# A change to a kernel

A Trainium2 kernel in raw Bass. Each change is traced through the code before it is run; then its result is given, and at the end why.

## The inputs

From the reference program:

~~~python
D_MODEL = 2048
BATCH = 1
SEQ = 256
DEPTH = 1
CHUNK = 64
SB_HEADS = 8
SB_HEAD_DIM = 128
SB_WIDTH = SB_HEADS * SB_HEAD_DIM
SB_QBLOCK = 128
HG_HEADS = 8
HG_KEY_DIM = 128
HG_VAL_DIM = 128
HG_WIDTH = HG_HEADS * HG_KEY_DIM
HG_VWIDTH = HG_HEADS * HG_VAL_DIM
RMS_EPS = 1e-6
PEER_HEADS = 8
PEER_HALF = 128
PEER_QDIM = 2 * PEER_HALF
N_KEYS = 128
N_EXPERTS = N_KEYS * N_KEYS
PEER_TOPK = 16
PEER_TOKBLOCK = 128
DEEPNORM_ALPHA = (2.0 * DEPTH) ** 0.25
DEEPNORM_BETA = (8.0 * DEPTH) ** -0.25
LN_EPS = 1e-5
IN_SIZES = (SB_WIDTH, SB_WIDTH, SB_WIDTH,
            HG_WIDTH, HG_WIDTH, HG_VWIDTH, HG_VWIDTH,
            D_MODEL, D_MODEL)
IN_OFFSETS = tuple(int(v) for v in np.cumsum(IN_SIZES)[:-1])
D_IN = int(sum(IN_SIZES))
kernel_name = "hybrid_sb_hgrn2_peer_deepnorm_block"
_drawn_inputs = setup_inputs
def setup_inputs(seed: int = 0) -> dict:
    key = jax.random.key(seed)
    ks = jax.random.split(key, 20)
    def nrm(k, shape, scale):
        return jax.random.normal(k, shape, jnp.float32) * scale
    L = DEPTH
    return {
        "x": nrm(ks[0], (BATCH, SEQ, D_MODEL), 1.0),
        "c": nrm(ks[1], (BATCH, D_MODEL), 1.0),
        "w_ada": nrm(ks[2], (L, D_MODEL, 6 * D_MODEL), 0.5 * D_MODEL ** -0.5),
        "b_ada": nrm(ks[3], (L, 6 * D_MODEL), 0.01),
        "w_in": nrm(ks[4], (L, D_MODEL, D_IN), D_MODEL ** -0.5),
        "hg_lb_logits": nrm(ks[5], (DEPTH + 1, HG_WIDTH), 0.1),
        "hg_norm_g": 1.0 + nrm(ks[6], (L, HG_VWIDTH), 0.02),
        "w_branch_a": nrm(ks[7], (L, SB_WIDTH, D_MODEL), SB_WIDTH ** -0.5),
        "w_branch_b": nrm(ks[8], (L, HG_VWIDTH, D_MODEL), HG_VWIDTH ** -0.5),
        "w_out": nrm(ks[9], (L, D_MODEL, D_MODEL), DEEPNORM_BETA * D_MODEL ** -0.5),
        "ln1_g": 1.0 + nrm(ks[10], (L, D_MODEL), 0.02),
        "ln1_b": nrm(ks[11], (L, D_MODEL), 0.02),
        "peer_wq": nrm(ks[12], (L, D_MODEL, PEER_HEADS * PEER_QDIM), D_MODEL ** -0.5),
        "peer_subkeys": nrm(ks[13], (L, PEER_HEADS, 2, N_KEYS, PEER_HALF), PEER_HALF ** -0.5),
        "peer_u": nrm(ks[14], (L, N_EXPERTS, D_MODEL), D_MODEL ** -0.5),
        "peer_v": nrm(ks[15], (L, N_EXPERTS, D_MODEL), DEEPNORM_BETA),
        "ln2_g": 1.0 + nrm(ks[16], (L, D_MODEL), 0.02),
        "ln2_b": nrm(ks[17], (L, D_MODEL), 0.02),
    }
def setup_inputs(seed=0):
    import zlib
    import numpy as np
    out = dict(_drawn_inputs(seed))
    spreads = {}
    factors = {'hg_norm_g': 3.181, 'ln2_g': 2.899, 'ln2_b': 2.826}
    for name, (base, spread) in spreads.items():
        noise = np.random.default_rng([zlib.crc32(name.encode()), seed]).standard_normal(out[name].shape)
        drawn = base * np.exp(spread * noise) if base else spread * noise
        out[name] = __import__('jax').numpy.asarray(drawn.astype(out[name].dtype))
    for name, factor in factors.items():
        out[name] = (out[name] * factor).astype(out[name].dtype)
    return out
~~~

## The kernel

This version passes the check below. Parts that the changes do not touch are left out, as marked.

~~~python
import math
from contextlib import ExitStack, contextmanager
import numpy as np
import concourse.bass as bass
from concourse import mybir
F32 = mybir.dt.float32
U32 = mybir.dt.uint32
ALU = mybir.AluOpType
ACT = mybir.ActivationFunctionType
AX_X = mybir.AxisListType.X
ds = bass.ds
P = 128
TOKENS = 256
BLOCKS = TOKENS // P
D_MODEL = 2048
KT = D_MODEL // P
HEADS = 8
HEAD_DIM = 128
COLS = 256
PAIRS = HEADS * HEAD_DIM // COLS
CHUNK = KT * COLS
BRANCH_KT = HEADS * HEAD_DIM // P
LEVELS = 7
ADA_COLS = 4096
# ... lines 25 to 29 left out
ALPHA = 2.0 ** 0.25
LN_EPS = 1e-5
# ... lines 32 to 39 stand in the diff
QUERY0 = OUT0 + D_MODEL // COLS
N_CHUNKS = QUERY0 + D_MODEL // COLS
C_IDENT = 0
C_ONES = C_IDENT + P
C_LATER = C_ONES + P
# ... lines 45 to 54 left out
    before = c[:, C_BEFORE:C_LEVELS].reshape(P, 3, P)
# ... lines 56 to 65 left out
class Steps:
    def __init__(self, engine, sem):
        self.engine, self.sem, self.base, self.n = engine, sem, 0, 0
    def step(self, instruction):
        instruction.then_inc(self.sem, 1)
        self.n += 1
    def settle(self):
        self.engine.wait_ge(*self.reached())
    def reached(self):
        return self.sem, self.base + self.n
    def link(self, instruction):
        self.step(instruction)
        self.settle()
    @contextmanager
    def loop(self, count, steps):
        before = self.base + self.n
        with self.engine.Fori(0, count) as i:
            self.base, self.n = i * steps + before, 0
# ... lines 84 to 90 stand in the diff
            return ctx.enter_context(nc.sbuf_tensor(name, shape, dt))
        def sem(name):
            return ctx.enter_context(nc.semaphore(name))
        from_one = []
        def sem1(name):
            from_one.append(sem(name))
            return from_one[-1]
# ... lines 98 to 103 stand in the diff
        ln_slot = [arena[:, c * CHUNK:(c + 1) * CHUNK].rearrange("p (a n) -> p a n", a=2) for c in (4, 6)]
        buf_a = sb("buf_a", [P, CHUNK])
        h_t = buf_a[:].rearrange("p (k t) -> p k t", k=KT)
# ... lines 107 to 112 stand in the diff
        gate1, shift2, scale2, gate2 = (mod_rows[:, n * D_MODEL:(n + 1) * D_MODEL] for n in range(4))
        row = D_MODEL
        u_slot = [arena[:, s * row:(s + 1) * row] for s in (4, 5, 6, 7)]
        v_slot = [arena[:, s * row:(s + 1) * row] for s in (8, 9, 10, 11)] + [shift2, scale2]\
            + [arena[:, s * row:(s + 1) * row] for s in (0, 1)]
        late_scores = gate1.rearrange("p (c n) -> p c n", c=2 * HEADS)
        cst = sb("cst", [P, C_END])
        ident, ones = cst[:, C_IDENT:C_ONES], cst[:, C_ONES:C_LATER]
        later = cst[:, C_LATER:C_BEFORE]
# ... lines 122 to 132 stand in the diff
        lb_max, lb_sum = small[:, 0:8], small[:, 8:16]
        sq_sum, rstd = small[:, 16:20], small[:, 20:24]
        ln_stats = [a.rearrange("p (a c) -> p a c", a=4) for a in (small[:, 24:48], small[:, 64:88])]
# ... lines 136 to 139 left out
        work = sb("work", [P, WORK])
        at = [0]
        def part(n):
# ... lines 143 to 150 stand in the diff
        a_log = part(768).rearrange("p (h s) -> p h s", h=2)
        a_w = part(768).rearrange("p (h s) -> p h s", h=2)
        at[0] = 0
        f_gate, f_key, f_log, f_cum, hq_t = (part(512) for _ in range(5))
# ... lines 155 to 163 left out
        pq_t = [part(512) for _ in range(2)]
# ... lines 165 to 178 left out
        late = pq_t[0][:, 0:256].rearrange("p (c n) -> p c n", c=2)
        act, gel, wgt = part(TOPK), part(TOPK), part(TOPK)
        diag = part(V_RING * P).rearrange("p (s n) -> p s n", s=V_RING)
# ... lines 182 to 196 stand in the diff
        s_hq, s_hv, s_eg, s_g, s_x3 = sem("hq_ready"), sem("hv_ready"), sem("g_exp"), sem1("g_ready"), sem("factors")
        s_lv, s_lvr, s_sc = sem("level_products"), sem("levels_read"), sem1("hgrn_scores")
        s_cr, s_crr, s_o, s_rs = sem("cross_products"), sem("cross_ready"), sem("o_products"), sem("rstd_ready")
        s_on, s_tr, s_bt = sem("o_normed"), sem("o_transposed"), sem1("hgrn_ready")
        s_ea, s_eb, s_a, s_am, s_bm = sem1("ga_exp"), sem1("gb_exp"), sem("branch_a"), sem1("a_merged"), sem1("b_merged")
        s_mm, s_row, s_mg = sem("mod_row_products"), sem1("mod_rows_ready"), sem1("merged_ready")
        s_xr, s_ln, s_sk = sem("x_rows_loaded"), [sem("ln1_loaded"), sem("ln2_loaded")], sem("subkeys_loaded")
        s_half, s_cen = sem("first_half_summed"), sem("rows_read")
        s_y, s_var, s_std, s_xn, s_fin = sem1("out_added"), sem("ln_var"), sem("ln_rstd"), sem("x_normed"), sem("rows_final")
# ... lines 206 to 211 left out
        u_used = [sem1(f"u{s}_used") for s in range(U_RING)]
        v_loaded = [sem(f"v{s}_loaded") for s in range(V_RING)]
        v_used = [sem1(f"v{s}_used") for s in range(V_RING)]
        s_gel, s_wgt, s_dg, s_out = sem("gelu_ready"), sem("weights_ready"), sem("diag_ready"), sem("out_stored")
        block = ctx.enter_context(nc.Block())
        halves = [slice(0, D_MODEL // 2), slice(D_MODEL // 2, D_MODEL)]
        def wait_alone(engine, sem, value):
# ... lines 219 to 225 stand in the diff
        F_END = tuple(n + m * 4 for n, m in zip(F_QUERY, (1, 1, 0, 0)))
# ... lines 227 to 248 stand in the diff
            sp.dma_start(xr, x_rows).then_inc(s_xr, 16)
            stream(2, OUT0, range(4), F_OUT)
            sp.wait_ge(s_mg, 1 + GATES)
            sp.dma_start(sk, subkeys_t).then_inc(s_sk, 16)
            stream(4, QUERY0, range(2), F_QUERY)
            for s in range(2):
                sp.wait_ge(used[s], 1 + F_END[s])
            sp.dma_start(ln_slot[1], ln_rows[2:4, :].partition_broadcast(P)).then_inc(s_ln[1], 16)
            for b in range(BLOCKS):
                for j, c in enumerate(halves):
                    sp.wait_ge(s_fin, 2 * b + j + 1)
                    sp.dma_start(out[b * P:(b + 1) * P, c], h2[:, b, c]).then_inc(s_out, 16)
            sp.wait_ge(s_out, 16 * 2 * BLOCKS)
        @block.gpsimd
# ... lines 263 to 277 stand in the diff
            pool.dma_start(ln_slot[0], ln_rows[0:2, :].partition_broadcast(P)).then_inc(s_ln[0], 16)
            def take(indices, ring_loaded, b, h, heads, n):
# ... lines 280 to 283 left out
                pool.tensor_copy(indices[:], expert[:, b, ds(h * TOPK, TOPK)]).then_inc(s_now, 1)
# ... lines 285 to 323 left out
            with pool.Fori(0, HEADS) as i:
                gather(1, i, i + HEADS)
        @block.scalar
# ... lines 327 to 355 stand in the diff
                run(f_gate, ps[:, 0, :], ACT.Exp, scale=-1.0).then_inc(s_ef, 1)
                act_e.wait_ge(s_f, i * 2 + 2)
                run(f_log, f_gate, ACT.Ln).then_inc(s_lf, 1)
                act_e.wait_ge(used[1], i + (1 + F_HGRN[1] + 1))
                run(hq_t, ps[:, 1, :], ACT.Copy).then_inc(s_hq, 1)
                act_e.wait_ge(s_d, i + 1)
                run(decay[:, 0:4], decay[:, 0:4], ACT.Exp).then_inc(s_x2, 1)
                run(decay[:, 4:8], decay[:, 4:8], ACT.Exp).then_inc(s_x2, 1)
                act_e.wait_ge(used[2], i + (1 + F_HGRN[2] + 1))
                run(hv_rows, ps[:, 2, :].rearrange("p (b n) -> p b n", b=2), ACT.Copy).then_inc(s_hv, 1)
                act_e.wait_ge(s_cr, i + 1)
                run(cross_t, ps[:, 2, 0:256].rearrange("p (h t) -> p h t", h=2), ACT.Copy).then_inc(s_crr, 1)
                act_e.wait_ge(s_o, i + 1)
# ... lines 369 to 375 stand in the diff
                run(g_exp, ps[:, 7, :], ACT.Exp, scale=-1.0).then_inc(s_eg, 1)
            with me.loop(GATES, 0) as i:
                act_e.wait_ge(used[0], i + (1 + F_GATE[0] + 1))
                act_e.wait_ge(s_am, 1 + i)
                run(ga_exp, ps[:, 0, :], ACT.Exp, scale=-1.0).then_inc(s_ea, 1)
# ... lines 381 to 389 stand in the diff
                run(ln_rstd[b], ln_log[b], ACT.Exp, scale=-0.5).then_inc(s_std, 1)
            for b in range(BLOCKS):
                rstd_of_ln(b, b + 1)
            for b in range(BLOCKS):
                for g in range(4):
                    act_e.wait_ge(s_h2p, b * 4 + g + 1)
# ... lines 396 to 440 left out
        LEVEL_BANKS = (3, 5, 0, 3)
        @block.tensor
        def _(pe):
            mm = nc.tensor.matmul
            def project_t(bank, slot, rhs, tiles=KT, first=0, halves=range(2)):
                for c in halves:
                    for k in range(tiles):
                        last = mm(ps[:, bank, c * TOKENS:(c + 1) * TOKENS], ring[slot][:, first + k, c * P:(c + 1) * P],
                                  rhs[:, k, :], start=(k == 0), stop=(k == tiles - 1))
                return last
            def project_rows(bank, slot, lhs, blocks=range(BLOCKS)):
                for b in blocks:
                    for k in range(KT):
# ... lines 454 to 496 stand in the diff
                project_t(0, 0, h_t).then_inc(used[0], 1)
                pe.wait_ge(loaded[1], i * 16 + (F_HGRN[1] + 1) * 16)
                project_t(1, 1, h_t).then_inc(used[1], 1)
                pe.wait_ge(loaded[2], i * 16 + (F_HGRN[2] + 1) * 16)
                project_rows(2, 2, h_t).then_inc(used[2], 1)
# ... lines 502 to 506 left out
                for m in range(4):
                    bank = LEVEL_BANKS[m]
# ... lines 509 to 529 left out
                project_t(7, 3, h_t, halves=[1]).then_inc(used[3], 1)
                pe.wait_ge(s_on, i + 1)
                for m in range(4):
# ... lines 533 to 540 stand in the diff
                project_t(0, 0, h_t).then_inc(used[0], 1)
                pe.wait_ge(loaded[1], i * 16 + (F_GATE[1] + 1) * 16)
                pe.wait_ge(s_eb, 1 + i)
                project_t(1, 1, h_t).then_inc(used[1], 1)
                pe.wait_ge(loaded[2], i * 16 + (F_GATE[2] + 1) * 16)
                pe.wait_ge(s_am, 1 + i)
# ... lines 547 to 561 stand in the diff
                    if b:
                        pe.wait_ge(s_h2t, (b - 1) * 4 + g + 1)
# ... lines 564 to 599 left out
            weigh_rows(1, 2 * HEADS - 1, skip=VECTOR_ROWS)
        @block.vector
# ... lines 602 to 610 stand in the diff
            dve.wait_ge(s_sig, 1)
            me.link(v.tensor_scalar(cond_sig, cond_sig, 1.0, None, ALU.add))
            me.link(v.reciprocal(cond_sig, cond_sig))
            me.link(v.tensor_tensor(cond, cond_in, cond_sig, ALU.mult))
            dve.wait_ge(s_sig, 2)
            me.link(v.tensor_tensor(lb_sum, logits[:, 0], logits[:, 1], ALU.add))
# ... lines 617 to 664 stand in the diff
                me.link(v.reciprocal(f_gate, f_gate))
                for h in range(2):
                    v.tensor_scalar(f_gate[:, h * 256:(h + 1) * 256], f_gate[:, h * 256:(h + 1) * 256],
                                    lb_rest[:, ds(i * 2 + h, 1)], lb[:, ds(i * 2 + h, 1)], ALU.mult, ALU.add).then_inc(s_f, 1)
# ... lines 669 to 676 left out
                for h in range(2):
                    end = cum[:, h, 0, P - 1:P]
                    v.tensor_scalar(far[:, h, 0], cum[:, h, 0], -1.0, end, ALU.mult, ALU.add)
                    v.tensor_copy(far[:, h, 1], cum[:, h, 1])
                for n in range(LEVELS):
# ... lines 682 to 684 left out
                    end = c[:, :, 0, half - 1:half].to_broadcast([P, 256 // half, half])
                    v.tensor_tensor(d[:, :, 0], end, c[:, :, 0], ALU.subtract)
# ... lines 687 to 693 stand in the diff
                v.tensor_tensor(far[:, :, 0], far[:, :, 0], key[:, :, 0], ALU.mult)
# ... lines 695 to 702 left out
                for m in range(4):
                    dve.wait_ge(s_lv, i * 4 + (m + 1))
                    dve.wait_ge(s_sc, i * 4 + (m + 1))
                    bank = LEVEL_BANKS[m]
                    v.tensor_tensor(masked.rearrange("p l t -> p (l t)"), ps[:, bank:bank + 2, :].rearrange("p a n -> p (a n)"),
                                    level_mask, ALU.mult).then_inc(s_lvr, 1)
# ... lines 709 to 715 stand in the diff
                last.then_inc(s_on, 1)
                dve.wait_ge(s_eg, i + 1)
                me.link(v.tensor_scalar(g_exp, g_exp, 1.0, None, ALU.add))
# ... lines 719 to 724 left out
                dve.wait_ge(s_tr, i + 1)
# ... lines 726 to 732 stand in the diff
                dve.wait_ge(s_eb, i + 2)
                me.link(v.tensor_scalar(gb_exp, gb_exp, 1.0, None, ALU.add))
# ... lines 735 to 738 left out
                dve.wait_ge(used[2], i + (1 + F_GATE[2] + 1))
                v.tensor_tensor(m_b, ps[:, 3, :], gb_exp, ALU.mult).then_inc(s_bm, 1)
                dve.wait_ge(s_am, i + 2)
# ... lines 742 to 766 stand in the diff
                        .then_inc(s_y, 1)
# ... lines 768 to 775 stand in the diff
                v.tensor_scalar(ln_mv[b][:, 1:2], ln_mv[b][:, 1:2], LN_EPS, None, ALU.add).then_inc(s_var, 1)
# ... lines 777 to 858 left out
            def merge_block1():
# ... lines 860 to 862 left out
                part = u_slot[0]
                for e in VECTOR_ROWS:
                    s = e % V_RING
                    dve.wait_ge(v_loaded[s], BLOCKS * SLOTS // V_RING * 16)
                    if e == VECTOR_ROWS[0]:
                        row = v.tensor_scalar(part, v_slot[s], wgt[:, e:e + 1], None, ALU.mult)
                    else:
                        row = v.scalar_tensor_tensor(out=part, in0=v_slot[s], scalar=wgt[:, e:e + 1], in1=part, op0=ALU.mult, op1=ALU.add)
# ... lines 871 to 924 left out
def kernel(x, c, w_ada, b_ada, w_in, hg_lb_logits, hg_norm_g, w_branch_a, w_branch_b, w_out,
# ... lines 926 to 928 left out
    def f32(a):
        return np.asarray(a)
    def chunked(w):
        rows, n = w.shape
# ... lines 933 to 943 stand in the diff
        "consts": constants(),
# ... lines 945 to 952 stand in the diff
        "ln_rows": np.stack([f32(a)[0] for a in (ln1_g, ln1_b, ln2_g, ln2_b)]),
        "subkeys_t": f32(peer_subkeys)[0].reshape(2 * HEADS, N_KEYS, P).transpose(2, 0, 1),
# ... lines 955 to 964 left out
~~~

## The check

Each version is built for the chip and then run in the instruction-level simulator with its race detector on. The run must end, and the outputs must be finite and agree with the reference within bounds. A version can fail by a data race, a semaphore race, a deadlock, NaN or inf, wrong values, a read of memory that it has not written, or a refusal by the build. The simulator fills memory that was never written with NaN and refuses most reads of bytes that still belong to an earlier tile.

## Change 1, to the kernel above

~~~diff
--- before.py
+++ after.py
@@ -32,8 +32,13 @@
 RMS_EPS = 1e-6
 Z_SCALE = 1.0 / math.sqrt(HEAD_DIM)
 LOWEST = -3.0e38
+EARLY_PAIRS = 3
+EARLY_TILES = EARLY_PAIRS * 2 * COLS // P
+EARLY_STEPS = KT // 2
+MOD_COLS = 4 * P
+V_BANKS, V_SLOTS, V_TURNS = (7, 2, 2, 2), (0, 1, 2, 2), (0, 0, 0, 1)
 ATTN0 = 0
-HGRN0 = ATTN0 + 3 * PAIRS
+HGRN0 = ATTN0 + PAIRS + 2
 GATE0 = HGRN0 + 4 * PAIRS
 GATES = D_MODEL // COLS
 OUT0 = GATE0 + 3 * GATES
@@ -84,7 +89,7 @@
             yield i
             assert self.n == steps, (self.n, steps)
         self.base, self.n = before + count * steps, 0
-def block_kernel(nc, consts, x_rows, x_t, cond_cols, ada, ada_bias, weights, lb_logits, norm_gain,
+def block_kernel(nc, consts, x_rows, x_t, cond_cols, ada_early, ada_late, bias_cols, bias_late, w_early, weights, lb_logits, norm_gain,
                  ln_rows, subkeys_t, expert_u, expert_v, out):
     with ExitStack() as ctx:
         def sb(name, shape, dt=F32):
@@ -98,6 +103,7 @@
         arena = sb("arena", [P, 7 * CHUNK])
         ring = [arena[:, s * CHUNK:(s + 1) * CHUNK].rearrange("p (k n) -> p k n", k=KT) for s in range(4)]
         ada_slot = [arena[:, (4 + s) * CHUNK:(5 + s) * CHUNK] for s in range(2)]
+        early_slot = [arena[:, (4 + s) * CHUNK:(4 + s) * CHUNK + 2 * EARLY_TILES * P].rearrange("p (k n) -> p k n", k=2) for s in range(2)]
         branch_in = arena[:, 6 * CHUNK:7 * CHUNK].rearrange("p (a k t) -> p a k t", a=2, k=BRANCH_KT)
         attn_t, hgrn_t = branch_in[:, 0], branch_in[:, 1]
         h2_t = arena[:, 6 * CHUNK:7 * CHUNK].rearrange("p (k t) -> p k t", k=KT)
@@ -107,6 +113,7 @@
         xr = buf_a[:].rearrange("p (b n) -> p b n", b=BLOCKS)
         buf_b = sb("buf_b", [P, CHUNK])
         merged_t = buf_b[:].rearrange("p (k t) -> p k t", k=KT)
+        qk_t = buf_b[:].rearrange("p (i c h t) -> p i c h t", i=PAIRS, c=2, h=2)
         decay = buf_b[:].rearrange("p (l m t) -> p l m t", l=8, m=4)
         h2 = buf_b[:].rearrange("p (b n) -> p b n", b=BLOCKS)
         mod_rows = sb("mod_rows", [P, 4 * D_MODEL])
@@ -122,11 +129,12 @@
         before = cst[:, C_BEFORE:C_LEVELS]
         level_mask = cst[:, C_LEVELS:C_IOTA]
         iota = cst[:, C_IDENT + C_IOTA:C_END]
-        cols = sb("cols", [P, 128])
+        cols = sb("cols", [P, 161])
         cond_in, cond_sig, cond = cols[:, 0:16], cols[:, 16:32], cols[:, 32:48]
         shift1, scale1 = cols[:, 48:64], cols[:, 64:80]
         lb, lb_rest, norm_col = cols[:, 80:88], cols[:, 88:96], cols[:, 96:104]
         rms_eps = cols[:, 120:121]
+        shift1_bias, scale1_bias, one_col = cols[:, 128:144], cols[:, 144:160], cols[:, 160:161]
         first_act = cols[:, 124:124 + U_RING]
         logits = cols[:, 104:120].rearrange("p (a h) -> p a h", a=2)
         small = sb("small", [P, 88])
@@ -143,8 +151,7 @@
             at[0] += n
             assert at[0] <= WORK, at[0]
             return work[:, at[0] - n:at[0]]
-        q_t = part(512).rearrange("p (h t) -> p h t", h=2)
-        k_t = part(512).rearrange("p (h t) -> p h t", h=2)
+        mod_sum = [part(MOD_COLS) for _ in range(2)]
         v_rows = part(512).rearrange("p (b n) -> p b n", b=BLOCKS)
         a_exp = part(768).rearrange("p (h s) -> p h s", h=2)
         a_pen = part(768).rearrange("p (h s) -> p h s", h=2)
@@ -182,15 +189,18 @@
         u_now, v_now = sb("u_now", [P, TOPK], U32), sb("v_now", [P, TOPK], U32)
         ps = ctx.enter_context(nc.psum_tensor("ps", [P, 8, 512], F32))
         s_const, s_x, s_cols = sem("const_loaded"), sem("x_loaded"), sem("cols_loaded")
-        s_bias = [sem("bias1_loaded"), sem("bias2_loaded")]
+        s_bias = sem("late_bias_loaded")
         loaded = [sem(f"slot{s}_loaded") for s in range(4)]
         used = [sem1(f"slot{s}_used") for s in range(4)]
         ada_loaded = [sem(f"ada{s}_loaded") for s in range(2)]
         ada_used = [sem1(f"ada{s}_used") for s in range(2)]
         dve_step, act_step = sem("vector_steps"), sem("scalar_steps")
+        early_loaded = [sem(f"early{s}_loaded") for s in range(2)]
+        early_used = [sem1(f"early{s}_used") for s in range(2)]
+        s_ones, s_first_mod = sem("ones_ready"), sem("first_products_summed")
         s_cleared, s_zero, s_sig, s_cond = sem("sums_cleared"), sem("mod_rows_cleared"), sem("cond_exp"), sem("cond_ready")
         s_mod, s_modc, s_h = sem("mod_products"), sem("mod_cols_ready"), sem("h_ready")
-        s_q, s_k, s_v, s_z, s_log = sem1("q_ready"), sem1("k_ready"), sem1("v_ready"), sem("scores"), sem("log_ready")
+        s_q, s_k, s_v, s_z, s_log = sem("q_ready"), sem("k_ready"), sem("v_ready"), sem("scores"), sem("log_ready")
         s_pen, s_tail, s_u, s_wexp, s_w = sem("penalty"), sem("tails"), sem("w_log"), sem("w_exp"), sem("w_ready")
         s_pv, s_at = sem("attn_products"), sem1("attn_ready")
         s_ef, s_f, s_lf, s_d, s_x2 = sem("f_exp"), sem("f_ready"), sem("f_log_ready"), sem("decay_logs"), sem("decay_exp")
@@ -219,7 +229,7 @@
             engine.wait_ge(sem, value)
             engine.nop(nofuse=True)
         F_ATTN = (4, 4, 4, 4)
-        F_HGRN = tuple(n + m * PAIRS for n, m in zip(F_ATTN, (1, 1, 1, 0)))
+        F_HGRN = tuple(n + m * 2 for n, m in zip(F_ATTN, (1, 1, 1, 0)))
         F_GATE = tuple(n + PAIRS for n in F_HGRN)
         F_OUT = tuple(n + m * GATES for n, m in zip(F_GATE, (1, 1, 1, 0)))
         F_QUERY = tuple(n + 2 for n in F_OUT)
@@ -227,22 +237,28 @@
         @block.sync
         def _(sp):
             sp.dma_start(cols[:, 0:16], cond_cols).then_inc(s_cols, 16)
+            sp.dma_start(cols[:, 128:160], bias_cols).then_inc(s_cols, 16)
             sp.dma_start(logits, lb_logits).then_inc(s_cols, 16)
             sp.dma_start(norm_col, norm_gain).then_inc(s_cols, 16)
-            with sp.Fori(0, 4) as i:
-                for s in range(4):
-                    sp.wait_ge(used[s], 1 + i)
-                    sp.dma_start(arena[:, s * CHUNK:(s + 1) * CHUNK], ada[ds((i * 4 + s) * P, P), 0:ADA_COLS])\
-                        .then_inc(loaded[s], 16)
+            for g in range(EARLY_STEPS):
+                for a in range(2):
+                    n = 2 * g + a
+                    s = n % 4
+                    sp.wait_ge(used[s], 1 + n // 4)
+                    sp.dma_start(arena[:, s * CHUNK:(s + 1) * CHUNK], ada_early[n * P:(n + 1) * P, :]).then_inc(loaded[s], 16)
+                sp.wait_ge(early_used[g % 2], 1 + g // 2)
+                sp.dma_start(early_slot[g % 2].rearrange("p k n -> p (k n)"), w_early[g * P:(g + 1) * P, :])\
+                    .then_inc(early_loaded[g % 2], 16)
+                if g == 0:
+                    sp.dma_start(buf_a[:], x_t).then_inc(s_x, 16)
             sp.dma_start(cst[:], consts).then_inc(s_const, 16)
-            sp.dma_start(buf_a[:], x_t).then_inc(s_x, 16)
             def stream(turns, first, slots, filled):
                 with sp.Fori(0, turns) as i:
                     for s in slots:
                         sp.wait_ge(used[s], i + (1 + filled[s]))
                         sp.dma_start(arena[:, s * CHUNK:(s + 1) * CHUNK],
                                      weights[ds((i * len(slots) + first + s) * P, P), :]).then_inc(loaded[s], 16)
-            stream(PAIRS, ATTN0, range(3), F_ATTN)
+            stream(2, ATTN0, range(3), F_ATTN)
             stream(PAIRS, HGRN0, range(4), F_HGRN)
             stream(GATES, GATE0, range(3), F_GATE)
             sp.wait_ge(used[1], 1 + F_OUT[1])
@@ -263,15 +279,17 @@
         def _(pool):
             for x in from_one:
                 pool.sem_inc(x, 1)
+            nc.gpsimd.memset(one_col, 1.0).then_inc(s_ones, 1)
             nc.gpsimd.memset(mod_rows[:], 0.0).then_inc(s_zero, 1)
             pool.wait_ge(s_zero, 1)
-            pool.dma_start(mod_rows[0:1, :], ada_bias[0:1, ADA_COLS:]).then_inc(s_bias[1], 16)
-            pool.wait_ge(used[3], 1 + 2)
+            pool.dma_start(mod_rows[0:1, :], bias_late).then_inc(s_bias, 16)
+            for s in range(2):
+                pool.wait_ge(early_used[s], 1 + EARLY_STEPS // 2)
             for g in range(2):
                 with pool.Fori(0, KT // 2) as i:
                     for s in range(2):
                         pool.wait_ge(ada_used[s], i + (1 + g * KT // 2))
-                        pool.dma_start(ada_slot[s], ada[ds((i * 2 + s) * P, P), (g + 1) * ADA_COLS:(g + 2) * ADA_COLS])\
+                        pool.dma_start(ada_slot[s], ada_late[ds((i * 2 + s) * P, P), g * ADA_COLS:(g + 1) * ADA_COLS])\
                             .then_inc(ada_loaded[s], 16)
             for s in range(2):
                 pool.wait_ge(ada_used[s], 1 + KT)
@@ -327,29 +345,43 @@
         def _(act_e):
             me = Steps(act_e, act_step)
             run = nc.scalar.activation
-            act_e.wait_ge(s_cleared, 1)
-            act_e.dma_start(buf_b[0:1, :], ada_bias[0:1, 0:ADA_COLS]).then_inc(s_bias[0], 16)
-            act_e.wait_ge(s_cols, 48)
+            act_e.wait_ge(s_cols, 64)
             run(cond_sig, cond_in, ACT.Exp, scale=-1.0).then_inc(s_sig, 1)
             act_e.wait_ge(s_cond, 1)
             run(logits, logits, ACT.Exp).then_inc(s_sig, 1)
+            act_e.wait_ge(s_x, 16)
             act_e.wait_ge(s_modc, 1)
-            act_e.wait_ge(s_x, 16)
-            for k in range(KT // 2, KT):
-                run(h_t[:, k], h_t[:, k], ACT.Identity, bias=shift1[:, k:k + 1], scale=scale1[:, k:k + 1]).then_inc(s_h, 1)
-            with me.loop(PAIRS, 2) as i:
-                act_e.wait_ge(used[0], i + (1 + F_ATTN[0] + 1))
-                run(q_t, ps[:, 0, :].rearrange("p (h t) -> p h t", h=2), ACT.Copy, scale=Z_SCALE).then_inc(s_q, 1)
-                act_e.wait_ge(s_z, i + 1)
+            for g in range(EARLY_STEPS):
+                act_e.wait_ge(s_mod, g + 1)
+                for k in range(2 * g, 2 * g + 2):
+                    me.step(run(shift1[:, k:k + 1], ps[:, 6 + g % 2, k % 2:k % 2 + 1], ACT.Identity, bias=shift1_bias[:, k:k + 1]))
+                    me.step(run(scale1[:, k:k + 1], ps[:, 6 + g % 2, 2 + k % 2:3 + k % 2], ACT.Identity, bias=scale1_bias[:, k:k + 1]))
+                me.settle()
+                for k in range(2 * g, 2 * g + 2):
+                    run(h_t[:, k], h_t[:, k], ACT.Identity, bias=shift1[:, k:k + 1], scale=scale1[:, k:k + 1]).then_inc(s_h, 1)
+            def q_copy(pair, bank):
+                run(qk_t[:, pair, 0], ps[:, bank, :].rearrange("p (h t) -> p h t", h=2), ACT.Copy, scale=Z_SCALE).then_inc(s_q, 1)
+            def v_copy(pair):
+                act_e.wait_ge(used[V_SLOTS[pair]], 1 + F_ATTN[V_SLOTS[pair]] + V_TURNS[pair] + 1)
+                run(v_rows, ps[:, V_BANKS[pair], :].rearrange("p (b n) -> p b n", b=2), ACT.Copy).then_inc(s_v, 1)
+            act_e.wait_ge(s_first_mod, 1)
+            for pair in (0, 2, 1):
+                q_copy(pair, 2 * pair)
+            v_copy(0)
+            for pair in range(PAIRS):
+                act_e.wait_ge(s_z, pair + 1)
                 me.link(run(a_exp, ps[:, 3:5, 0:384], ACT.Abs))
                 me.link(run(a_exp, a_exp, ACT.Exp, scale=-1.0))
                 run(a_log, a_exp, ACT.Ln, bias=1.0).then_inc(s_log, 1)
-                act_e.wait_ge(s_u, i + 1)
+                act_e.wait_ge(s_u, pair + 1)
                 run(a_w, a_w, ACT.Exp).then_inc(s_wexp, 1)
-                act_e.wait_ge(used[2], i + (1 + F_ATTN[2] + 1))
-                run(v_rows, ps[:, 2, :].rearrange("p (b n) -> p b n", b=2), ACT.Copy).then_inc(s_v, 1)
-                act_e.wait_ge(s_pv, i + 1)
-                run(attn_t[:, ds(i * 2, 2), :], ps[:, 7, :].rearrange("p (h t) -> p h t", h=2), ACT.Copy).then_inc(s_at, 1)
+                act_e.wait_ge(s_pv, pair + 1)
+                run(attn_t[:, 2 * pair:2 * pair + 2, :], ps[:, 7, :].rearrange("p (h t) -> p h t", h=2), ACT.Copy).then_inc(s_at, 1)
+                if pair == EARLY_PAIRS - 1:
+                    act_e.wait_ge(used[0], 1 + F_ATTN[0] + 2)
+                    q_copy(EARLY_PAIRS, 0)
+                if pair + 1 < PAIRS:
+                    v_copy(pair + 1)
             with me.loop(PAIRS, 5) as i:
                 act_e.wait_ge(used[0], i + (1 + F_HGRN[0] + 1))
                 act_e.wait_ge(s_bt, 1 + i)
@@ -369,7 +401,7 @@
                 for m in range(4):
                     me.step(run(masked[:, m], ps[:, 5, m * P:(m + 1) * P], ACT.Square, accum_out=sq_sum[:, m:m + 1]))
                 me.settle()
-                act_e.wait_ge(s_cleared, 2)
+                act_e.wait_ge(s_cleared, 1)
                 me.link(run(rstd, sq_sum, ACT.Ln, scale=1.0 / HEAD_DIM, bias=rms_eps))
                 run(rstd, rstd, ACT.Exp, scale=-0.5).then_inc(s_rs, 1)
                 act_e.wait_ge(used[3], i + (1 + F_HGRN[3] + 1))
@@ -381,9 +413,9 @@
                 act_e.wait_ge(used[1], i + (1 + F_GATE[1] + 1))
                 act_e.wait_ge(s_bm, 1 + i)
                 run(gb_exp, ps[:, 1, :], ACT.Exp, scale=-1.0).then_inc(s_eb, 1)
-                for n in range(2):
-                    act_e.wait_ge(s_mm, i * 2 + (n + 1))
-                    run(mod_rows[:, ds((i * 2 + n) * 512, 512)], ps[:, 5 + n, :], ACT.Copy).then_inc(s_row, 1)
+            for n in range(16):
+                act_e.wait_ge(s_mm, n + 1)
+                run(mod_rows[:, n * 512:(n + 1) * 512], ps[:, 5 + n % 2, :], ACT.Copy).then_inc(s_row, 1)
             def rstd_of_ln(b, n):
                 act_e.wait_ge(s_var, n)
                 me.link(run(ln_log[b], ln_mv[b][:, 1:2], ACT.Ln))
@@ -454,43 +486,80 @@
                         last = mm(ps[:, bank, b * COLS:(b + 1) * COLS], lhs[:, k, b * P:(b + 1) * P],
                                   ring[slot][:, k, :], start=(k == 0), stop=(k == KT - 1))
                 return last
-            pe.wait_ge(s_const, 16)
-            pe.wait_ge(used[3], 1 + F_ATTN[3])
-            for k in range(2 * KT):
-                last = mm(ps[:, 0, k:k + 1], buf_b[:, k * P:(k + 1) * P], ones[:, 0:1], start=True, stop=True)
-            last.then_inc(s_mod, 1)
-            pe.wait_ge(s_h, KT)
-            with pe.Fori(0, PAIRS) as i:
-                pe.wait_ge(loaded[0], i * 16 + (F_ATTN[0] + 1) * 16)
-                pe.wait_ge(s_q, 1 + i)
-                project_t(0, 0, h_t).then_inc(used[0], 1)
-                pe.wait_ge(loaded[1], i * 16 + (F_ATTN[1] + 1) * 16)
-                pe.wait_ge(s_k, 1 + i)
-                project_t(1, 1, h_t).then_inc(used[1], 1)
-                pe.wait_ge(s_q, i + 2)
-                pe.wait_ge(s_k, i + 2)
+            pe.wait_ge(s_ones, 1)
+            for g in range(EARLY_STEPS):
+                pe.wait_ge(used[(2 * g + 1) % 4], 2 + (2 * g + 1) // 4)
+                for j in range(4):
+                    last = mm(ps[:, 6 + g % 2, j:j + 1], mod_sum[g % 2][:, j * P:(j + 1) * P], one_col, start=True, stop=True)
+                last.then_inc(s_mod, 1)
+                pe.wait_ge(early_loaded[g % 2], (g // 2 + 1) * 16)
+                for k in range(2):
+                    pe.wait_ge(s_h, 2 * g + k + 1)
+                    for c in range(EARLY_TILES):
+                        first, end = g == 0 and k == 0, g == EARLY_STEPS - 1 and k == 1
+                        last = mm(ps[:, c // 2, c % 2 * TOKENS:(c % 2 + 1) * TOKENS], early_slot[g % 2][:, k, c * P:(c + 1) * P],
+                                  h_t[:, 2 * g + k, :], start=first and c % 2 == 0, stop=end, skip_group_check=True)
+                if g == EARLY_STEPS - 1:
+                    last.then_inc(s_first_mod, 1)
+                else:
+                    last.then_inc(early_used[g % 2], 1)
+            def scores(pair):
                 for h in range(2):
-                    mm(ps[:, 3 + h, 0:256], k_t[:, h, 0:P], q_t[:, h, :], start=True, stop=True)
-                    last = mm(ps[:, 3 + h, 256:384], k_t[:, h, P:2 * P], q_t[:, h, P:2 * P], start=True, stop=True)
+                    mm(ps[:, 3 + h, 0:256], qk_t[:, pair, 1, h, 0:P], qk_t[:, pair, 0, h, :], start=True, stop=True)
+                    last = mm(ps[:, 3 + h, 256:384], qk_t[:, pair, 1, h, P:2 * P], qk_t[:, pair, 0, h, P:2 * P], start=True, stop=True)
                 last.then_inc(s_z, 1)
-                pe.wait_ge(loaded[2], i * 16 + (F_ATTN[2] + 1) * 16)
-                pe.wait_ge(s_v, 1 + i)
-                project_rows(2, 2, h_t, [0])
-                pe.wait_ge(s_pen, i + 1)
+            def tails(pair):
+                pe.wait_ge(s_pen, pair + 1)
                 for h in range(2):
                     mm(ps[:, 5 + h, 0:384], later, a_pen[:, h, :], start=True, stop=False, skip_group_check=True)
                     last = mm(ps[:, 5 + h, P:2 * P], ones, a_pen[:, h, 256:384], start=False, stop=True, skip_group_check=True)
                 last.then_inc(s_tail, 1)
-                project_rows(2, 2, h_t, [1]).then_inc(used[2], 1)
-                pe.wait_ge(s_v, i + 2)
-                pe.wait_ge(s_w, i + 1)
-                pe.wait_ge(s_at, 1 + i)
+            def attend(pair):
+                pe.wait_ge(s_v, pair + 1)
+                pe.wait_ge(s_w, pair + 1)
+                pe.wait_ge(s_at, 1 + pair)
                 for h in range(2):
                     mm(ps[:, 7, h * 256:(h + 1) * 256], v_rows[:, 0, h * P:(h + 1) * P], a_w[:, h, 0:256],
                        start=True, stop=False, skip_group_check=True)
                     last = mm(ps[:, 7, h * 256 + P:(h + 1) * 256], v_rows[:, 1, h * P:(h + 1) * P], a_w[:, h, 256:384],
                               start=False, stop=True, skip_group_check=True)
                 last.then_inc(s_pv, 1)
+            pe.wait_ge(loaded[0], (F_ATTN[0] + 1) * 16)
+            project_rows(V_BANKS[0], 0, h_t, [0])
+            project_rows(V_BANKS[0], 0, h_t, [1]).then_inc(used[0], 1)
+            pe.wait_ge(s_const, 16)
+            pe.wait_ge(s_q, EARLY_PAIRS)
+            pe.wait_ge(s_k, EARLY_PAIRS)
+            scores(0)
+            pe.wait_ge(loaded[1], (F_ATTN[1] + 1) * 16)
+            project_rows(V_BANKS[1], 1, h_t, [0])
+            tails(0)
+            project_rows(V_BANKS[1], 1, h_t, [1]).then_inc(used[1], 1)
+            attend(0)
+            scores(1)
+            pe.wait_ge(loaded[2], (F_ATTN[2] + 1) * 16)
+            pe.wait_ge(s_v, 2)
+            project_rows(V_BANKS[2], 2, h_t, [0])
+            tails(1)
+            project_rows(V_BANKS[2], 2, h_t, [1]).then_inc(used[2], 1)
+            attend(1)
+            scores(2)
+            pe.wait_ge(loaded[0], (F_ATTN[0] + 2) * 16)
+            project_t(0, 0, h_t, halves=[0])
+            tails(2)
+            project_t(0, 0, h_t, halves=[1]).then_inc(used[0], 1)
+            attend(2)
+            pe.wait_ge(loaded[1], (F_ATTN[1] + 2) * 16)
+            project_t(1, 1, h_t).then_inc(used[1], 1)
+            pe.wait_ge(loaded[2], (F_ATTN[2] + 2) * 16)
+            pe.wait_ge(s_v, 3)
+            project_rows(V_BANKS[3], 2, h_t, [0])
+            pe.wait_ge(s_q, PAIRS)
+            pe.wait_ge(s_k, PAIRS)
+            scores(3)
+            project_rows(V_BANKS[3], 2, h_t, [1]).then_inc(used[2], 1)
+            tails(3)
+            attend(3)
             pe.wait_ge(s_at, 1 + PAIRS)
             with pe.Fori(0, PAIRS) as i:
                 pe.wait_ge(loaded[0], i * 16 + (F_HGRN[0] + 1) * 16)
@@ -533,8 +602,6 @@
                     last = nc.tensor.transpose(ps[:, 6, m * P:(m + 1) * P], o_norm[:, m], ident)
                 last.then_inc(s_tr, 1)
             pe.wait_ge(s_bt, 1 + PAIRS)
-            for s in range(2):
-                pe.wait_ge(ada_used[s], 1 + KT)
             with pe.Fori(0, GATES) as i:
                 pe.wait_ge(loaded[0], i * 16 + (F_GATE[0] + 1) * 16)
                 pe.wait_ge(s_ea, 1 + i)
@@ -547,15 +614,23 @@
                 project_t(2, 2, attn_t, BRANCH_KT).then_inc(s_a, 1)
                 pe.wait_ge(s_bm, 1 + i)
                 project_t(3, 2, hgrn_t, BRANCH_KT, BRANCH_KT).then_inc(used[2], 1)
-                pe.wait_ge(s_row, i * 2 + 1)
-                for n in range(2):
-                    mm(ps[:, 5 + n, :], ones, mod_rows[:, ds((i * 2 + n) * 512, 512)], start=True, stop=True).then_inc(s_mm, 1)
+            def spread_mod_rows(which):
+                for n in which:
+                    if n > 1:
+                        pe.wait_ge(s_row, n)
+                    mm(ps[:, 5 + n % 2, :], ones, mod_rows[:, n * 512:(n + 1) * 512], start=True, stop=True).then_inc(s_mm, 1)
+            for s in range(2):
+                pe.wait_ge(ada_used[s], 1 + KT)
+            spread_mod_rows(range(4))
             pe.wait_ge(s_mg, 1 + GATES)
-            with pe.Fori(0, 2) as i:
+            for i in range(2):
                 for s in range(4):
-                    pe.wait_ge(loaded[s], i * 16 + (F_OUT[s] + 1) * 16)
-                    pe.wait_ge(s_y, i * 4 + 1)
+                    pe.wait_ge(loaded[s], (F_OUT[s] + i + 1) * 16)
+                    if i:
+                        pe.wait_ge(s_y, 2 + s)
                     project_rows(s, s, merged_t).then_inc(used[s], 1)
+                    if i == 0:
+                        spread_mod_rows(range(4 + 3 * s, 7 + 3 * s))
             for b in range(BLOCKS):
                 pe.wait_ge(s_h2, b + 1)
                 for g in range(4):
@@ -602,9 +677,8 @@
         def _(dve):
             me = Steps(dve, dve_step)
             v = nc.vector
-            v.memset(buf_b[:], 0.0).then_inc(s_cleared, 1)
             v.memset(rms_eps, RMS_EPS).then_inc(s_cleared, 1)
-            dve.wait_ge(s_cols, 48)
+            dve.wait_ge(s_cols, 64)
             me.link(v.tensor_tensor(lb_max, logits[:, 0], logits[:, 1], ALU.max))
             me.step(v.tensor_tensor(logits[:, 0], logits[:, 0], lb_max, ALU.subtract))
             v.tensor_tensor(logits[:, 1], logits[:, 1], lb_max, ALU.subtract).then_inc(s_cond, 1)
@@ -617,48 +691,55 @@
             me.link(v.reciprocal(lb_sum, lb_sum))
             me.link(v.tensor_tensor(lb, logits[:, 0], lb_sum, ALU.mult))
             me.link(v.tensor_scalar(lb_rest, lb, -1.0, 1.0, ALU.mult, ALU.add))
-            def ada_tile(s, sums, k, turn):
-                dve.wait_ge(ada_loaded[s], turn * 16 + 16)
-                dve.wait_ge(ada_used[1 - s], turn + (1 + s))
-                v.scalar_tensor_tensor(out=sums, in0=ada_slot[s], scalar=cond[:, ds(k, 1)], in1=sums,
-                                       op0=ALU.mult, op1=ALU.add).then_inc(ada_used[s], 1)
-            dve.wait_ge(s_bias[0], 16)
-            with dve.Fori(0, 4) as i:
-                for s in range(4):
-                    dve.wait_ge(loaded[s], i * 16 + 16)
-                    dve.wait_ge(used[s - 1], i + (1 + (s > 0)))
-                    v.scalar_tensor_tensor(out=buf_b[:], in0=arena[:, s * CHUNK:(s + 1) * CHUNK], scalar=cond[:, ds(i * 4 + s, 1)],
-                                           in1=buf_b[:], op0=ALU.mult, op1=ALU.add).then_inc(used[s], 1)
-            dve.wait_ge(s_mod, 1)
-            me.step(v.tensor_copy(shift1, ps[:, 0, 0:KT]))
-            v.tensor_scalar(scale1, ps[:, 0, KT:2 * KT], 1.0, None, ALU.add).then_inc(s_modc, 1)
-            dve.wait_ge(s_modc, 1)
-            dve.wait_ge(s_x, 16)
-            for k in range(KT // 2):
-                v.tensor_scalar(h_t[:, k], h_t[:, k], scale1[:, k:k + 1], shift1[:, k:k + 1], ALU.mult, ALU.add).then_inc(s_h, 1)
-            dve.wait_ge(s_bias[1], 16)
-            sums = mod_rows[:, 0:ADA_COLS]
-            with me.loop(PAIRS, 2) as i:
-                for r in range(2):
-                    ada_tile(r, sums, i * 4 + r, i * 2)
-                dve.wait_ge(used[1], i + (1 + F_ATTN[1] + 1))
-                v.tensor_copy(k_t, ps[:, 1, :].rearrange("p (h t) -> p h t", h=2)).then_inc(s_k, 1)
-                dve.wait_ge(s_log, i + 1)
+            v.tensor_scalar(scale1_bias, scale1_bias, 1.0, None, ALU.add).then_inc(s_modc, 1)
+            for g in range(EARLY_STEPS):
+                total = mod_sum[g % 2]
+                if g > 1:
+                    dve.wait_ge(s_mod, g - 1)
+                for a in range(2):
+                    n = 2 * g + a
+                    s = n % 4
+                    tile = arena[:, s * CHUNK:(s + 1) * CHUNK].rearrange("p (r n) -> p r n", r=KT // 2)
+                    dve.wait_ge(loaded[s], (n // 4 + 1) * 16)
+                    for r in range(KT // 2):
+                        factor = cond[:, a * KT // 2 + r:a * KT // 2 + r + 1]
+                        if a == 0 and r == 0:
+                            row = v.tensor_scalar(total, tile[:, r], factor, None, ALU.mult)
+                        else:
+                            row = v.scalar_tensor_tensor(out=total, in0=tile[:, r], scalar=factor, in1=total, op0=ALU.mult, op1=ALU.add)
+                        if r < KT // 2 - 1:
+                            me.link(row)
+                    row.then_inc(used[s], 1)
+                    if a == 0:
+                        dve.wait_ge(used[s], 2 + n // 4)
+            dve.wait_ge(s_first_mod, 1)
+            for pair in range(EARLY_PAIRS):
+                v.tensor_copy(qk_t[:, pair, 1], ps[:, 2 * pair + 1, :].rearrange("p (h t) -> p h t", h=2)).then_inc(s_k, 1)
+            dve.wait_ge(s_const, 16)
+            for pair in range(PAIRS):
+                dve.wait_ge(s_log, pair + 1)
                 z = ps[:, 3:5, 0:384]
                 me.link(v.scalar_tensor_tensor(out=a_exp, in0=z, scalar=0.0, in1=a_log, op0=ALU.max, op1=ALU.add))
                 for h in range(2):
                     last = v.scalar_tensor_tensor(out=a_pen[:, h], in0=a_exp[:, h], scalar=-1.0, in1=before, op0=ALU.mult, op1=ALU.mult)
                 last.then_inc(s_pen, 1)
                 me.link(v.tensor_tensor(a_w, z, a_exp, ALU.subtract))
-                dve.wait_ge(s_tail, i + 1)
+                dve.wait_ge(s_tail, pair + 1)
                 v.tensor_tensor(a_w, ps[:, 5:7, 0:384], a_w, ALU.add).then_inc(s_u, 1)
-                dve.wait_ge(s_wexp, i + 1)
+                dve.wait_ge(s_wexp, pair + 1)
                 for h in range(2):
                     last = v.tensor_tensor(a_w[:, h], a_w[:, h], before, ALU.mult)
                 last.then_inc(s_w, 1)
-                for r in range(2):
-                    ada_tile(r, sums, i * 4 + (r + 2), i * 2 + 1)
-            sums = mod_rows[:, ADA_COLS:2 * ADA_COLS]
+                if pair == EARLY_PAIRS - 1:
+                    dve.wait_ge(used[1], 1 + F_ATTN[1] + 2)
+                    v.tensor_copy(qk_t[:, EARLY_PAIRS, 1], ps[:, 1, :].rearrange("p (h t) -> p h t", h=2)).then_inc(s_k, 1)
+            def ada_tile(s, sums, k, turn):
+                dve.wait_ge(ada_loaded[s], turn * 16 + 16)
+                dve.wait_ge(ada_used[1 - s], turn + (1 + s))
+                v.scalar_tensor_tensor(out=sums, in0=ada_slot[s], scalar=cond[:, ds(k, 1)], in1=sums,
+                                       op0=ALU.mult, op1=ALU.add).then_inc(ada_used[s], 1)
+            dve.wait_ge(s_bias, 16)
+            sums = mod_rows[:, 0:ADA_COLS]
             with me.loop(PAIRS, 9) as i:
                 dve.wait_ge(s_ef, i + 1)
                 me.link(v.tensor_scalar(f_gate, f_gate, 1.0, None, ALU.add))
@@ -687,7 +768,7 @@
                     last = v.tensor_tensor(d[:, :, 1], c[:, :, 1], end, ALU.subtract)
                 last.then_inc(s_d, 1)
                 for r in range(2):
-                    ada_tile(r, sums, i * 4 + r, i * 2 + KT // 2)
+                    ada_tile(r, sums, i * 4 + r, i * 2)
                 dve.wait_ge(s_x2, i * 2 + 2)
                 dve.wait_ge(s_hq, i + 1)
                 key, query = (x.rearrange("p (h b t) -> p h b t", h=2, b=2) for x in (f_key, hq_t))
@@ -709,7 +790,7 @@
                     dve.wait_ge(s_lvr, i * 4 + (m + 1))
                     v.tensor_reduce(score_t[:, m], masked.rearrange("p l t -> p t l"), AX_X, ALU.add).then_inc(s_sc, 1)
                 for r in range(2):
-                    ada_tile(r, sums, i * 4 + (r + 2), i * 2 + (KT // 2 + 1))
+                    ada_tile(r, sums, i * 4 + (r + 2), i * 2 + 1)
                 dve.wait_ge(s_rs, i + 1)
                 for m in range(4):
                     last = v.tensor_scalar(o_norm[:, m], ps[:, 5, m * P:(m + 1) * P], rstd[:, m:m + 1], None, ALU.mult)
@@ -726,7 +807,10 @@
                 dve.wait_ge(s_g, i + 2)
                 v.tensor_tensor(hgrn_t[:, ds(i * 2, 2), :], ps[:, 6, :].rearrange("p (h t) -> p h t", h=2),
                                 g_t.rearrange("p (h t) -> p h t", h=2), ALU.mult).then_inc(s_bt, 1)
+            sums = mod_rows[:, ADA_COLS:2 * ADA_COLS]
             with me.loop(GATES, 4) as i:
+                for r in range(2):
+                    ada_tile(r, sums, i * 2 + r, i + KT // 2)
                 dve.wait_ge(s_ea, i + 2)
                 me.link(v.tensor_scalar(ga_exp, ga_exp, 1.0, None, ALU.add))
                 me.link(v.reciprocal(ga_exp, ga_exp))
@@ -742,25 +826,26 @@
                 dve.wait_ge(s_bm, i + 2)
                 v.tensor_tensor(merged_t[:, ds(i * 2, 2), :], m_a.rearrange("p (h t) -> p h t", h=2),
                                 m_b.rearrange("p (h t) -> p h t", h=2), ALU.add).then_inc(s_mg, 1)
-            dve.wait_ge(s_row, 1 + 16)
-            dve.wait_ge(s_ln[0], 16)
-            spare = pq_t[1]
-            for n in range(4):
-                c = slice(n * 512, (n + 1) * 512)
-                me.link(v.scalar_tensor_tensor(out=spare, in0=scale2[:, c], scalar=1.0, in1=ln_slot[0][:, 1, c], op0=ALU.add, op1=ALU.mult))
-                me.link(v.tensor_tensor(shift2[:, c], shift2[:, c], spare, ALU.add))
-            me.link(v.scalar_tensor_tensor(out=scale2, in0=scale2, scalar=1.0, in1=ln_slot[0][:, 0], op0=ALU.add, op1=ALU.mult))
+            def gain_and_bias():
+                dve.wait_ge(s_row, 1 + 16)
+                dve.wait_ge(s_ln[0], 16)
+                spare = pq_t[1]
+                for n in range(4):
+                    c = slice(n * 512, (n + 1) * 512)
+                    me.link(v.scalar_tensor_tensor(out=spare, in0=scale2[:, c], scalar=1.0, in1=ln_slot[0][:, 1, c], op0=ALU.add, op1=ALU.mult))
+                    me.link(v.tensor_tensor(shift2[:, c], shift2[:, c], spare, ALU.add))
+                me.link(v.scalar_tensor_tensor(out=scale2, in0=scale2, scalar=1.0, in1=ln_slot[0][:, 0], op0=ALU.add, op1=ALU.mult))
             gain2, bias2 = scale2, shift2
             dve.wait_ge(s_xr, 16)
+            dve.wait_ge(s_row, 1 + 4)
             y = out_term
-            with me.loop(2, 8) as i:
+            for i in range(2):
                 for s in range(4):
                     dve.wait_ge(used[s], i + (1 + F_OUT[s] + 1))
                     dve.wait_ge(s_y, i * 4 + (1 + s))
-                    c = ds((i * 4 + s) * COLS, COLS)
-                    g = mod_rows[:, ds((i * 4 + s) * COLS, COLS)]
+                    c = slice((i * 4 + s) * COLS, (i * 4 + s + 1) * COLS)
                     for b in range(BLOCKS):
-                        last = v.scalar_tensor_tensor(out=y[:, b], in0=g, scalar=1.0, in1=ps[:, s, b * COLS:(b + 1) * COLS],
+                        last = v.scalar_tensor_tensor(out=y[:, b], in0=gate1[:, c], scalar=1.0, in1=ps[:, s, b * COLS:(b + 1) * COLS],
                                                       op0=ALU.add, op1=ALU.mult)
                     me.link(last)
                     v.scalar_tensor_tensor(out=xr[:, :, c], in0=xr[:, :, c], scalar=ALPHA, in1=y, op0=ALU.mult, op1=ALU.add)\
@@ -768,8 +853,10 @@
                     if s % 2:
                         dve.wait_ge(s_y, i * 4 + (2 + s))
                         for b in range(BLOCKS):
-                            me.step(v.bn_stats(ln_stats[b][:, ds(i * 2 + s // 2, 1)].rearrange("p a c -> p (a c)"),
-                                               xr[:, b, ds((i * 4 + (s - 1)) * COLS, 512)]))
+                            me.step(v.bn_stats(ln_stats[b][:, i * 2 + s // 2:i * 2 + s // 2 + 1].rearrange("p a c -> p (a c)"),
+                                               xr[:, b, (i * 4 + (s - 1)) * COLS:(i * 4 + (s + 1)) * COLS]))
+                if i == 0:
+                    gain_and_bias()
             me.settle()
             def mean_and_variance(b):
                 me.link(v.bn_aggr(ln_mv[b], ln_stats[b].rearrange("p a c -> p (a c)")))
@@ -933,11 +1020,15 @@
         return w.reshape(rows // P, P, n // COLS, COLS).transpose(2, 1, 0, 3).reshape(n // COLS, P, rows // P * COLS)
     w = chunked(f32(w_in)[0])
     sb_q, sb_k, sb_v, hg_q, hg_f, hg_i, hg_g = (w[n * PAIRS:(n + 1) * PAIRS] for n in range(7))
+    early = np.stack([sb_q[:EARLY_PAIRS], sb_k[:EARLY_PAIRS]], axis=1).reshape(EARLY_PAIRS * 2, P, EARLY_STEPS, 2, COLS)
+    attention = np.stack([sb_v[0], sb_v[1], sb_v[2], sb_q[3], sb_k[3], sb_v[3]])
+    ada = f32(w_ada)[0]
+    ada_early = ada[:, :ADA_COLS].reshape(2, KT // 2, P, 2, EARLY_STEPS, 2 * P).transpose(4, 0, 2, 1, 3, 5)
     gate_a, gate_b = w[7 * PAIRS:7 * PAIRS + GATES], w[7 * PAIRS + GATES:]
     branches = np.concatenate([chunked(f32(w_branch_a)[0]), chunked(f32(w_branch_b)[0])], axis=2)
     def woven(*roles):
         return np.stack(roles, axis=1).reshape(-1, P, CHUNK)
-    weights = np.concatenate([woven(sb_q, sb_k, sb_v), woven(hg_f, hg_q, hg_i, hg_g), woven(gate_a, gate_b, branches),
+    weights = np.concatenate([attention, woven(hg_f, hg_q, hg_i, hg_g), woven(gate_a, gate_b, branches),
                               chunked(f32(w_out)[0]), chunked(f32(peer_wq)[0])])
     x = f32(x)[0]
     arrays = {
@@ -945,8 +1036,11 @@
         "x_rows": x.reshape(BLOCKS, P, D_MODEL).transpose(1, 0, 2),
         "x_t": x.reshape(TOKENS, KT, P).transpose(2, 1, 0).reshape(P, CHUNK),
         "cond_cols": f32(c)[0].reshape(KT, P).T,
-        "ada": f32(w_ada)[0],
-        "ada_bias": f32(b_ada),
+        "ada_early": ada_early.reshape(2 * EARLY_STEPS * P, CHUNK),
+        "ada_late": ada[:, ADA_COLS:],
+        "bias_cols": f32(b_ada)[0, :ADA_COLS].reshape(2 * KT, P).T,
+        "bias_late": f32(b_ada)[:, ADA_COLS:],
+        "w_early": early.transpose(2, 1, 3, 0, 4).reshape(EARLY_STEPS * P, 4 * EARLY_TILES * P // 2),
         "weights": weights.reshape(N_CHUNKS * P, CHUNK),
         "lb_logits": f32(hg_lb_logits).reshape(2, HEADS, HEAD_DIM).transpose(2, 0, 1),
         "norm_gain": f32(hg_norm_g)[0].reshape(HEADS, HEAD_DIM).T,
~~~

### Trace

1. The hunks in order.
 - Constants: EARLY_PAIRS 3, EARLY_TILES 12, EARLY_STEPS 8, MOD_COLS 512, the V tables, HGRN0.
 - Signature and aliases: `early_slot` in arena chunks 4 and 5, `qk_t` in `buf_b`, `cols` widened to 161, `mod_sum` in place of `q_t`/`k_t`.
 - Semaphores: `early_loaded`, `early_used` (sem1), `s_ones`, `s_first_mod`; `s_bias` becomes one semaphore; `s_q`, `s_k`, `s_v` now start at 0; F_HGRN changes.
 - sync: 16 ada tiles and 8 early weight tiles, then two attention turns.
 - gpsimd: `one_col`, `bias_late`, a wait on `early_used`, new ada offsets.
 - scalar: modulation columns, `h_t`, q and v copies, row spreading after the gates.
 - tensor: early projections into banks 0 to 5, column sums in banks 6 and 7, unrolled attention, `spread_mod_rows`.
 - vector: `mod_sum`, k copies, ada tiles moved to the HGRN and gate loops, unrolled output loop.
 - host arrays repacked.

2. Early ada ring. sync waits `used[s], 1 + n // 4`; vector waits `loaded[s], (n // 4 + 1) * 16` and ends each tile with `row.then_inc(used[s], 1)`. At n=0 the wait is 1, met by the initial increment; at n=6 slot 2 needs 2, supplied by n=2; at n=15 slot 3 needs 4, supplied by n=11. Each `used` finishes at 5, matching F_ATTN=4 plus 1.

3. Could `total` be read or overwritten too soon? Rows are ordered by `me.link(row)`, and the last row of a=0 by `dve.wait_ge(used[s], 2 + n // 4)`. The tensor engine waits for `used[(2 * g + 1) % 4]` at `2 + (2 * g + 1) // 4`: g=0 slot 1 at 2, g=3 slot 3 at 3, g=7 slot 3 at 5. Reuse is held by `dve.wait_ge(s_mod, g - 1)`, so g=2 waits for g=0's products. This closes.

4. Column products go to bank 6 + g%2, each with start=True on its own column and no accumulation. The Trainium skill's PSUM page says start clears only the bits, not the data, so earlier columns survive. ScalarE reads the bank after `s_mod, g + 1`, and TensorE writes it again at g+2 only after `s_h` at g reached 2g+2, which ScalarE posts after `me.settle()`. No bank conflict there. The operand `one_col` is written under `s_ones`, which TensorE waits for; `scale1_bias` is final under `s_modc`, which ScalarE waits for.

5. Accumulation in banks 0 to 5: `start=first and c % 2 == 0`. For c=0 the bank's bits are cleared; c=1 has no start, finds its columns' bits clear and overwrites. Later k add. Both halves of each bank are therefore right. Shapes: 2*12*128=3072 columns of `early_slot`, within 4096, and the host array has 3072 per row: 2 k, 6 roles, 256 columns.

6. Early weight ring. sync waits `early_used[g % 2], 1 + g // 2`. TensorE finishes a step with:
`if g == EARLY_STEPS - 1: last.then_inc(s_first_mod, 1)`
`else: last.then_inc(early_used[g % 2], 1)`.
By hand: `early_used[0]` starts at 1 and gains from g=0, 2, 4, 6, ending at 5. `early_used[1]` starts at 1 and gains from g=1, 3, 5, ending at 4. Step g=7 goes to `s_first_mod` instead. sync's own largest demand on index 1 is at g=7: 1+3=4, which is met. So all eight tiles load.

7. Who else waits on it? gpsimd has `pool.wait_ge(early_used[s], 1 + EARLY_STEPS // 2)` for s in 0, 1. The demand is 1+4=5 for both. Index 0 reaches 5. Is index 1 ever raised to 5? The only increments on this new name are the `from_one` one and the `else` arm; the name is new, and no hunk adds another. It stays at 4. The wait on index 1 never passes.

8. Consequence. gpsimd stands before `pool.dma_start(ada_slot[s], ada_late[...])`, so no `ada_loaded` increment occurs. VectorE runs attention, then in the first HGRN turn reaches `ada_tile(r, sums, i * 4 + r, i * 2)` with `dve.wait_ge(ada_loaded[s], turn * 16 + 16)`, 16 against 0, and stops. ScalarE and TensorE then starve on the later HGRN semaphores from VectorE, and sync on `used`. Nothing in that chain can raise `early_used[1]`.

9. Does something fail before that? Attention: `scores(0)` writes banks 3 and 4 after `s_q` 3 and `s_k` 3, so all six early banks are read. v of pair 0 goes to bank 7, last read by ScalarE before g=7's `s_h`. `project_rows(V_BANKS[1], ...)` writes bank 2 after `s_q` 3; pair 2 writes it after `s_v` 2; pair 3 after `s_v` 3. `attend(0)` rewrites bank 7 after `s_v` 1. `v_copy(pair + 1)` overwrites `v_rows` after `s_pv, pair + 1`. These are ordered.

10. Weight order: `attention` is v0, v1, v2, q3, k3, v3 and the stream loads i*3+s; slots 0, 1, 2 then 0, 1, 2 match V_SLOTS (0,1,2,2) and the q and k projections from slots 0 and 1. `v_copy(0)` waits `used[0]` at 6, which the pair 0 projection supplies. F_HGRN is (6,6,6,4), as the streams give.

11. Build-time counts: the `mod_sum` pair takes 1024 columns, as `q_t` and `k_t` did, so the WORK assertion is unaffected. `cols` grows by 132 bytes per partition. The gate loop still links four times, and the ScalarE gate loop none. The output loop is no longer a counted loop.

12. Later spreading: n=2 waits `s_row` 2, given by ScalarE's copy of n=0; the total is 4+3*4=16 products, matching 16 copies. This would be sound, but the run does not reach it.

13. Weighing: nothing earlier was found to race or read unwritten bytes. The missing increment on `early_used[1]` holds on every schedule, 4 against a demand of 5. The forecast is a hang: gpsimd waits for ever and VectorE stalls on `ada_loaded` in the first HGRN turn.

Verdict before the run: it deadlocks (chance of passing: 3 in 100).

### Result

The version deadlocked.

~~~text
DeadlockException: Deadlock detected!
simulate(): machine quiescent with 14 timeline(s) still parked — deadlock:
  The program has branches, so an instruction said to be still to come may never run.
  Core 0: PL is stuck at I-381 (RegisterMove, just after kernel.py:285): early1_used (Sem121) is 4 and must be >= 5. Everything found on this core that adds to it has run; PE I-2020 (Matmult, kernel.py:500) is the last in program order.
  Core 0: ACT is stuck at I-1412 (Activation, kernel.py:399): cross_products (Sem156) is 0 and must be >= 1. PE I-2468 (Matmult, kernel.py:574) would add 1, but comes 2 instructions after I-2466, where PE is stuck.
  Core 0: PE is stuck at I-2466 (EventSemaphore, just before kernel.py:574): factors (Sem152) is 0 and must be >= 1. DVE I-4306 (TensorTensor, kernel.py:782) would add 1, but comes 22 instructions after I-4269, where DVE is stuck.
  Core 0: DVE is stuck at I-4269 (RegisterAlu, just before kernel.py:739): ada0_loaded (Sem112) is 0 and must be >= 16. PL I-396 (DMACopy, kernel.py:292) would add 16, but comes 4 instructions after I-381, where PL is stuck; 1 m
~~~

## Trying a fix

Step 7 found this fault. In the message, PL at I-381 finds `early1_used` at 4 and needs 5; the last adder is PE I-2020. DVE's 0 against 16 on `ada0_loaded` follows from it, then PE on `factors` and ACT on `cross_products`. The message is cut after "1 m". A repair must give PL the release that g=7 posts on `s_first_mod`.

~~~diff
--- before.py
+++ after.py
@@ -284,6 +284,6 @@
             pool.wait_ge(s_zero, 1)
             pool.dma_start(mod_rows[0:1, :], bias_late).then_inc(s_bias, 16)
-            for s in range(2):
-                pool.wait_ge(early_used[s], 1 + EARLY_STEPS // 2)
+            pool.wait_ge(early_used[0], 1 + EARLY_STEPS // 2)
+            pool.wait_ge(s_first_mod, 1)
             for g in range(2):
                 with pool.Fori(0, KT // 2) as i:
~~~

`early_used[0]` reaches 5 at g=6 and releases chunk 4; the last product of g=7 raises `s_first_mod` to 1 and releases chunk 5, so both late tiles overwrite only consumed weights. No count changes. The risk is a fault behind the hang: the moved ada tiles, the row spreading and the unrolled output loop have not run yet. Their printed counts agree: turns 0 to 15, 16 copies, and `s_row` 17. Parts left out remain unchecked. Chance of passing: 87 in 100.

The patched version passed the check.

The run confirms the repair: the late ada loads, the row spreading and the unrolled output loop finished with outputs in bounds, though the patched version was not run on a chip. The patch cures the fault and keeps the whole change. GPSIMD still holds its first load of chunk 4 until g=7 is done, as the faulty loop meant to. The other place to mend is TensorE's last step, where nothing raises `early_used[1]`.

## Why change 1 failed

The deciding rule is from the code: a wait above the total of all increments of its semaphore cannot pass on any schedule. The last trip's release exists, but under the name `s_first_mod`.

Before the change GPSIMD waited for `used[3]`, and the early ada tiles and the weight ring used chunks 0 to 3 only. The change put `early_slot` into chunks 4 and 5, so a guard became necessary.

The Trainium skill's tensor engine page says that matmuls complete in program order, so the increment on the last matmul of g=7 shows that both slots have been read. A chip would hang on the failing version as well (not run).

The trace in hindsight. Steps 6 and 7 decided it. Step 8 is false in one phrase: "ScalarE and TensorE then starve on the later HGRN semaphores from VectorE". TensorE does wait for VectorE's `factors`, but ScalarE is parked on `cross_products`, which TensorE raises. Step 11's "still links four times" for the VectorE gate loop rests partly on left-out lines; the loop's own assertion bore it out when the version was built. The patched version, whose only difference is these waits, settles in the simulator the doubts closed in steps 9, 10 and 12; the failing run itself stopped before the spreading of step 12.

To carry over. Where any trip of a loop signals a different semaphore than the other trips, recount the final value of each per-slot semaphore, initial increment included, against every waiter on every engine.
